# Router logits computed with the router weights stationary, in two column halves of one PSUM bank, then summed and turned back by a small matmul

A Trainium2 kernel in raw Bass, reviewed for correctness before it was run.

## The reference

~~~python
import jax
import jax.numpy as jnp
from jax import lax
import numpy as np
D_MODEL = 2048
BATCH = 1
SEQ = 512
DEPTH = 1
CHUNK = 64
WINDOW = 128
WIN_CHUNKS = WINDOW // CHUNK
HEAD_DIM = 64
ATTN_WIDTH = D_MODEL // 2
N_Q_HEADS = ATTN_WIDTH // HEAD_DIM
N_KV_HEADS = 2
Q_PER_KV = N_Q_HEADS // N_KV_HEADS
KV_WIDTH = N_KV_HEADS * HEAD_DIM
POOL_WIDTH = D_MODEL - ATTN_WIDTH
POOL_WINDOWS = (2, 4, 8, 16)
N_POOL_GROUPS = len(POOL_WINDOWS)
POOL_GROUP = POOL_WIDTH // N_POOL_GROUPS
MIX_WIDTH = ATTN_WIDTH + POOL_WIDTH
MIX_IN = ATTN_WIDTH + 2 * KV_WIDTH + POOL_WIDTH
N_MEM = 256
X_HEADS = 4
X_HEAD_DIM = 128
X_WIDTH = X_HEADS * X_HEAD_DIM
N_GROUPS = 4
EXPERTS_PER_GROUP = 8
N_EXPERTS = N_GROUPS * EXPERTS_PER_GROUP
TOP_K = 2
D_FF_EXPERT = D_MODEL // 4
MOE_BLOCK = 128
EPS = 1e-6
NEG_INF = -1e30
kernel_name = "hybrid_swa_pool_memxattn_hmoe"
def rmsnorm(x, g):
    x32 = x.astype(jnp.float32)
    y = x32 * lax.rsqrt(jnp.mean(x32 * x32, axis=-1, keepdims=True) + EPS)
    return (y * g.astype(jnp.float32)).astype(x.dtype)
def alibi_slopes(n):
    return 2.0 ** (-8.0 * jnp.arange(1, n + 1, dtype=jnp.float32) / n)
def chunk_shift(t, n):
    if n == 0:
        return t
    pad = [(0, 0)] * t.ndim
    pad[1] = (n, 0)
    return jnp.pad(t, pad)[:, : t.shape[1]]
def sliding_window_attention(q, k, v, q_g, k_g, sinks):
    B, S, _ = q.shape
    nc = S // CHUNK
    q = rmsnorm(q.reshape(B, S, N_Q_HEADS, HEAD_DIM), q_g)
    k = rmsnorm(k.reshape(B, S, N_KV_HEADS, HEAD_DIM), k_g)
    v = v.reshape(B, S, N_KV_HEADS, HEAD_DIM)
    qc = q.reshape(B, nc, CHUNK, N_KV_HEADS, Q_PER_KV, HEAD_DIM)
    kc = k.reshape(B, nc, CHUNK, N_KV_HEADS, HEAD_DIM)
    vc = v.reshape(B, nc, CHUNK, N_KV_HEADS, HEAD_DIM)
    kb = jnp.concatenate([chunk_shift(kc, n) for n in range(WIN_CHUNKS - 1, -1, -1)], axis=2)
    vb = jnp.concatenate([chunk_shift(vc, n) for n in range(WIN_CHUNKS - 1, -1, -1)], axis=2)
    scores = jnp.einsum('bcqkgd,bcskd->bkgcqs', qc, kb,
                        preferred_element_type=jnp.float32) * (HEAD_DIM ** -0.5)
    i = jnp.arange(CHUNK)[:, None]
    slot = jnp.arange(WINDOW)[None, :]
    dist = jnp.abs(i + (WINDOW - CHUNK) - slot).astype(jnp.float32)
    slopes = alibi_slopes(N_Q_HEADS).reshape(N_KV_HEADS, Q_PER_KV)
    bias = -slopes[:, :, None, None] * dist
    src_chunk = jnp.arange(nc)[:, None] - (WIN_CHUNKS - 1) + slot // CHUNK
    valid = (src_chunk >= 0)[None, None, None, :, None, :]
    scores = jnp.where(valid, scores + bias[None, :, :, None], NEG_INF)
    sink = sinks.astype(jnp.float32).reshape(N_KV_HEADS, Q_PER_KV)[None, :, :, None, None, None]
    sink = jnp.broadcast_to(sink, scores.shape[:-1] + (1,))
    probs = jax.nn.softmax(jnp.concatenate([scores, sink], axis=-1), axis=-1)[..., :WINDOW]
    out = jnp.einsum('bkgcqs,bcskd->bcqkgd', probs.astype(vb.dtype), vb)
    return out.reshape(B, S, ATTN_WIDTH)
def multiscale_pool(u, pool_w, pool_scale):
    B, S, _ = u.shape
    ug = u.reshape(B, S, N_POOL_GROUPS, POOL_GROUP).astype(jnp.float32)
    cs = jnp.cumsum(ug, axis=1)
    count = jnp.arange(1, S + 1, dtype=jnp.float32)
    outs = []
    for gi, w in enumerate(POOL_WINDOWS):
        c = cs[:, :, gi]
        lag = jnp.pad(c[:, : S - w], ((0, 0), (w, 0), (0, 0)))
        mean = (c - lag) / jnp.minimum(count, float(w))[None, :, None]
        outs.append(mean - ug[:, :, gi])
    d = jnp.stack(outs, axis=2).astype(u.dtype)
    y = jnp.einsum('bsgc,gce->bsge', d, pool_w)
    return y.reshape(B, S, POOL_WIDTH) * pool_scale
def memory_cross_attention(h, mem_n, xq_w, xkv_w, xq_g, xk_g, xo_w):
    B, S, _ = h.shape
    M = mem_n.shape[1]
    q = rmsnorm((h @ xq_w).reshape(B, S, X_HEADS, X_HEAD_DIM), xq_g)
    k, v = jnp.split(mem_n @ xkv_w, 2, axis=-1)
    k = rmsnorm(k.reshape(B, M, X_HEADS, X_HEAD_DIM), xk_g)
    v = v.reshape(B, M, X_HEADS, X_HEAD_DIM)
    s = jnp.einsum('bqhd,bmhd->bhqm', q, k, preferred_element_type=jnp.float32) * (X_HEAD_DIM ** -0.5)
    p = jax.nn.softmax(s, axis=-1).astype(v.dtype)
    o = jnp.einsum('bhqm,bmhd->bqhd', p, v).reshape(B, S, X_WIDTH)
    return o @ xo_w
def hierarchical_moe(h, rg_w, rg_b, re_w, re_b, w_gate, w_up, w_down):
    B, S, D = h.shape
    T = B * S
    ht = h.reshape(T, D)
    g_logits = (ht @ rg_w).astype(jnp.float32) + rg_b.astype(jnp.float32)
    g_prob = jax.nn.softmax(g_logits, axis=-1)
    g_sel = jnp.argmax(g_logits, axis=-1)
    g_gate = jnp.take_along_axis(g_prob, g_sel[:, None], axis=-1)
    e_all = jnp.einsum('td,gde->tge', ht, re_w).astype(jnp.float32) + re_b.astype(jnp.float32)
    e_logits = jnp.take_along_axis(e_all, g_sel[:, None, None], axis=1)[:, 0]
    top_v, top_i = lax.top_k(e_logits, TOP_K)
    gate = g_gate * jax.nn.softmax(top_v, axis=-1)
    eid = g_sel[:, None] * EXPERTS_PER_GROUP + top_i
    A = T * TOP_K
    eid_f = eid.reshape(A).astype(jnp.int32)
    tok_f = jnp.repeat(jnp.arange(T, dtype=jnp.int32), TOP_K)
    gate_f = gate.reshape(A)
    order = jnp.argsort(eid_f)
    eid_s, tok_s, gate_s = eid_f[order], tok_f[order], gate_f[order]
    counts = jnp.bincount(eid_f, length=N_EXPERTS).astype(jnp.int32)
    start = jnp.cumsum(counts) - counts
    padded = (counts + MOE_BLOCK - 1) // MOE_BLOCK * MOE_BLOCK
    pad_end = jnp.cumsum(padded)
    pad_start = pad_end - padded
    dest = pad_start[eid_s] + (jnp.arange(A, dtype=jnp.int32) - start[eid_s])
    P = A + N_EXPERTS * MOE_BLOCK
    n_blocks = P // MOE_BLOCK
    slot_tok = jnp.zeros((P,), jnp.int32).at[dest].set(tok_s)
    slot_gate = jnp.zeros((P,), gate_s.dtype).at[dest].set(gate_s)
    blk_start = jnp.arange(n_blocks, dtype=jnp.int32) * MOE_BLOCK
    blk_expert = jnp.minimum(jnp.searchsorted(pad_end, blk_start, side='right'), N_EXPERTS - 1)
    xs = ht[slot_tok].reshape(n_blocks, MOE_BLOCK, D)
    def expert_block(args):
        xb, e = args
        return (jax.nn.silu(xb @ w_gate[e]) * (xb @ w_up[e])) @ w_down[e]
    ys = lax.map(expert_block, (xs, blk_expert)).reshape(P, D)
    ys = ys * slot_gate[:, None].astype(ys.dtype)
    out = jax.ops.segment_sum(ys, slot_tok, num_segments=T)
    return out.reshape(B, S, D)
def setup_inputs(seed: int = 0) -> dict:
    key = jax.random.key(seed)
    ks = jax.random.split(key, 25)
    f32 = jnp.float32
    nrm = lambda k, shape, scale: jax.random.normal(k, shape, f32) * scale
    gain = lambda k, shape: 1.0 + 0.02 * jax.random.normal(k, shape, f32)
    L = DEPTH
    return {
        "x": nrm(ks[0], (BATCH, SEQ, D_MODEL), 1.0),
        "mem": nrm(ks[1], (BATCH, N_MEM, D_MODEL), 1.0),
        "mix_norm_g": gain(ks[2], (L, D_MODEL)),
        "w_in": nrm(ks[3], (L, D_MODEL, MIX_IN), D_MODEL ** -0.5),
        "q_norm_g": gain(ks[4], (L, HEAD_DIM)),
        "k_norm_g": gain(ks[5], (L, HEAD_DIM)),
        "sink_logits": nrm(ks[6], (L, N_Q_HEADS), 0.5),
        "pool_w": nrm(ks[7], (L, N_POOL_GROUPS, POOL_GROUP, POOL_GROUP), POOL_GROUP ** -0.5),
        "pool_scale": gain(ks[8], (L, POOL_WIDTH)),
        "w_out": nrm(ks[9], (L, MIX_WIDTH, D_MODEL), MIX_WIDTH ** -0.5),
        "xattn_norm_g": gain(ks[10], (L, D_MODEL)),
        "mem_norm_g": gain(ks[11], (L, D_MODEL)),
        "xq_w": nrm(ks[12], (L, D_MODEL, X_WIDTH), D_MODEL ** -0.5),
        "xkv_w": nrm(ks[13], (L, D_MODEL, 2 * X_WIDTH), D_MODEL ** -0.5),
        "xq_norm_g": gain(ks[14], (L, X_HEAD_DIM)),
        "xk_norm_g": gain(ks[15], (L, X_HEAD_DIM)),
        "xo_w": nrm(ks[16], (L, X_WIDTH, D_MODEL), X_WIDTH ** -0.5),
        "ffn_norm_g": gain(ks[17], (L, D_MODEL)),
        "router_group_w": nrm(ks[18], (L, D_MODEL, N_GROUPS), D_MODEL ** -0.5),
        "router_group_b": nrm(ks[19], (L, N_GROUPS), 0.01),
        "router_expert_w": nrm(ks[20], (L, N_GROUPS, D_MODEL, EXPERTS_PER_GROUP), D_MODEL ** -0.5),
        "router_expert_b": nrm(ks[21], (L, N_GROUPS, EXPERTS_PER_GROUP), 0.01),
        "expert_w_gate": nrm(ks[22], (L, N_EXPERTS, D_MODEL, D_FF_EXPERT), D_MODEL ** -0.5),
        "expert_w_up": nrm(ks[23], (L, N_EXPERTS, D_MODEL, D_FF_EXPERT), D_MODEL ** -0.5),
        "expert_w_down": nrm(ks[24], (L, N_EXPERTS, D_FF_EXPERT, D_MODEL), D_FF_EXPERT ** -0.5),
    }
def reference(x, mem, mix_norm_g, w_in, q_norm_g, k_norm_g, sink_logits, pool_w, pool_scale,
              w_out, xattn_norm_g, mem_norm_g, xq_w, xkv_w, xq_norm_g, xk_norm_g, xo_w,
              ffn_norm_g, router_group_w, router_group_b, router_expert_w, router_expert_b,
              expert_w_gate, expert_w_up, expert_w_down):
    for l in range(DEPTH):
        h = rmsnorm(x, mix_norm_g[l])
        proj = h @ w_in[l]
        q, k, v, u = jnp.split(proj, [ATTN_WIDTH, ATTN_WIDTH + KV_WIDTH,
                                      ATTN_WIDTH + 2 * KV_WIDTH], axis=-1)
        a = sliding_window_attention(q, k, v, q_norm_g[l], k_norm_g[l], sink_logits[l])
        p = multiscale_pool(u, pool_w[l], pool_scale[l])
        x = x + jnp.concatenate([a, p], axis=-1) @ w_out[l]
        h = rmsnorm(x, xattn_norm_g[l])
        x = x + memory_cross_attention(h, rmsnorm(mem, mem_norm_g[l]), xq_w[l], xkv_w[l],
                                       xq_norm_g[l], xk_norm_g[l], xo_w[l])
        h = rmsnorm(x, ffn_norm_g[l])
        x = x + hierarchical_moe(h, router_group_w[l], router_group_b[l], router_expert_w[l],
                                 router_expert_b[l], expert_w_gate[l], expert_w_up[l],
                                 expert_w_down[l])
    return x
_drawn_inputs = setup_inputs
def setup_inputs(seed=0):
    import zlib
    import numpy as np
    out = dict(_drawn_inputs(seed))
    spreads = {}
    factors = {'mix_norm_g': 2.712,
     'q_norm_g': 6.319,
     'k_norm_g': 8.0,
     'sink_logits': 3.421,
     'xattn_norm_g': 8.0,
     'mem_norm_g': 5.878,
     'xq_norm_g': 5.533,
     'xk_norm_g': 8.0,
     'router_group_b': 32.384,
     'router_expert_b': 47.192,
     'ffn_norm_g': 8.0}
    for name, (base, spread) in spreads.items():
        noise = np.random.default_rng([zlib.crc32(name.encode()), seed]).standard_normal(out[name].shape)
        drawn = base * np.exp(spread * noise) if base else spread * noise
        out[name] = jnp.asarray(drawn.astype(out[name].dtype))
    for name, factor in factors.items():
        out[name] = (out[name] * factor).astype(out[name].dtype)
    return out
~~~

## The kernel before

This version passed the check below.

Parts that the change does not touch are left out, as marked.

~~~python
from contextlib import ExitStack
import concourse.bass as bass
from concourse import mybir
P = 128
F32 = mybir.dt.float32
I32 = mybir.dt.int32
F32R = mybir.dt.float32r
ALU = mybir.AluOpType
ACT = mybir.ActivationFunctionType
AX = mybir.AxisListType.X
ds = bass.ds
D = 2048
S = 512
NT = S // P
KD = D // P
HD = 64
NH = 16
CHUNK = 64
WIN = 3 * CHUNK
QKV = 1280
NCT = 18
NM = 256
XW = 512
XH = 4
XD = 128
POOLT = 8
NG, EPG = 4, 8
NE = NG * EPG
FF = 512
KF = FF // P
EPS = 1e-6
NEG = -1e30
SLOTS = 64
MORE = -(-S // SLOTS) - 1
NOVER = 2 * ((2 * S // (SLOTS + 1) + 1) // 2)
NBLK = NE + NOVER
TCOL = NBLK + 2
ABSENT = 1024
ROUND = 1.5 * 2.0 ** 29
CHK = 2048
TURN_BANKS = (2, 3, 6, 7)
POOL_BANKS = (4, 6, 7)
SCORE_BANKS = (0, 2, 1, 3)
LAST_BANKS = (6, 2, 6, 2, 4, 6, 2, 4)
NSLOT = 12
EXTRA = 3
NA = 4
NCOL = NG + NE
def hybrid_block(nc, x, mem, mix_norm_g, w_in, q_norm_g, k_norm_g, sink_logits, pool_w, pool_scale,
# ... lines 50 to 52 left out
    hn_dram = nc.dram_tensor("normed_rows", (S, D), F32, kind="Internal").ap()
    with ExitStack() as ctx:
        def sb(name, shape, dt=F32):
            return ctx.enter_context(nc.sbuf_tensor(name, shape, dt))
        def sem(name):
            return ctx.enter_context(nc.semaphore(name))
        with ExitStack() as shared:
            shared.enter_context(nc.sbuf_tensor("slots_0_1", [P, 2 * CHK], F32))
            in_hi = shared.enter_context(nc.sbuf_tensor("w_in_high", [P, 2, KD // 2, P], F32R))
            in_lo = shared.enter_context(nc.sbuf_tensor("w_in_low", [P, 2, KD // 2, P], F32R))
            att_lo = shared.enter_context(nc.sbuf_tensor("attention_low", [P, KD // 2, S], F32R))
            w_hi = shared.enter_context(nc.sbuf_tensor("weight_high", [P, 4, 2, 512], F32R))
            w_lo = shared.enter_context(nc.sbuf_tensor("weight_low", [P, 4, 2, 512], F32R))
            top = shared.enter_context(nc.sbuf_tensor("slots_10_11", [P, 2, CHK], F32R))
        ring = sb("weight_ring", [P, NSLOT * CHK])
        with nc.sbuf_tensor("normed_low", [P, NT, KD, P], F32R) as h_lo:
            pass
        X = sb("residual", [P, NT, D])
        with nc.sbuf_tensor("mix_high", [P, KD, S], F32R) as mix_hi:
            pass
        with ExitStack() as shared:
            shared.enter_context(nc.sbuf_tensor("below_last_y_low", [P, 6144], F32))
            last_lo = shared.enter_context(nc.sbuf_tensor("last_y_low", [P, 4, 512], F32R))
        H = sb("transposed_acts", [P, KD, S])
        with ExitStack() as shared:
            shared.enter_context(nc.sbuf_tensor("below_y", [P, D], F32))
            last_hi = shared.enter_context(nc.sbuf_tensor("last_y_high", [P, 4, 512], F32R))
            y_hi = shared.enter_context(nc.sbuf_tensor("y_high", [P, 4, 512], F32R))
            spread = shared.enter_context(nc.sbuf_tensor("spread", [P, S], F32R))
            shared.enter_context(nc.sbuf_tensor("ramp_of_tokens", [P, S], F32))
            last_spread = shared.enter_context(nc.sbuf_tensor("last_spread", [P, S], F32R))
        with nc.sbuf_tensor("pool_low", [P, KD // 2, S], F32R) as pool_lo:
            pass
        PB = sb("proj_buffer", [P, NCT * S])
        with ExitStack() as shared:
            tri_r = shared.enter_context(nc.sbuf_tensor("lower_triangle", [P, P], F32R))
            ones_r = shared.enter_context(nc.sbuf_tensor("ones_rounded", [P, P], F32R))
            M_r = shared.enter_context(nc.sbuf_tensor("picks_of_token", [P, NT + 1, NE], F32R))
            P_r = shared.enter_context(nc.sbuf_tensor("slot_of_pick", [P, 2 * NT, SLOTS], F32R))
            shared.enter_context(nc.sbuf_tensor("below_block_tokens", [P, 96], F32))
            Bv_r = shared.enter_context(nc.sbuf_tensor("block_tokens", [P, 2 * NT, TCOL], F32R))
        with nc.sbuf_tensor("y_low", [P, 4, 512], F32R) as y_lo:
            pass
        kx = sb("memory_keys_T", [P, XH, NM])
        vx = sb("memory_values", [P, NM // P, XW])
        ident = sb("identity", [P, P])
        ones = sb("ones", [P, P])
        blk = sb("head_blocks", [P, P])
        NGR = 4 * KD + POOLT + 4
        gT = sb("gains_T", [P, NGR])
        gF = sb("ffn_gain_by_row", [P, KD])
        stat = sb("norm_stats", [P, 3, 14])
        psq = sb("square_parts", [P, 2, NT, 4])
        eps = sb("eps", [P, 1])
        sink = sb("sink", [P, NH])
        rbias = sb("router_bias", [P, NCOL])
        sm = sb("softmax_stats", [P, 6, 8])
        qstat = sb("query_stats", [P, 3, NT, XH])
        cols = sb("slot_columns", [P, 1], I32)
        io = sb("ramp64", [P, 64])
        io64 = sb("ramp64_by_64", [P, 64])
        tok = sb("token_ids", [P, NT])
        ps = ctx.enter_context(nc.psum_tensor("ps", [P, 8, 512], F32))
        def slot(s):
            return ring[:, s * CHK:(s + 1) * CHK]
        hs = PB[:, 0:2 * D].rearrange("p (b d) -> p b d", b=2)
        proj = PB[:, :].rearrange("p (c s) -> p c s", s=S)
        qx = PB[:, 4096:6144].rearrange("p (h s) -> p h s", s=S)
        SX = PB[:, 6144:8192].rearrange("p (b n) -> p b n", b=2)
        wr = PB[:, 8192:8192 + KD * NCOL].rearrange("p (k c) -> p k c", c=NCOL)
        tri = PB[:, 8768:8896]
        tokf = PB[:, 8960:8960 + TCOL]
        gate = PB[:, 9024:9024 + TCOL]
        meta = PB[0:1, 9088:9088 + NOVER + 1].bitcast(I32)
        tramp = PB[:, 6656:7168]
        L = vx[:, :, :].rearrange("p m n -> p (m n)")[:, 512:512 + NT * (NG + 1) * EPG].rearrange("p (t c) -> p t c", t=NT)
        guT = ps[:, 1, :].rearrange("p (f n) -> p f n", n=P)
        whole = PB[:, 4096:5120].rearrange("p (b n) -> p b n", b=2)
        unused = PB[:, 5120:7168]
        vB = PB[:, 4096:5120].rearrange("p (e t c) -> p e t c", e=2, t=NT)
        spare = PB[:, 4096:6144].rearrange("p (t n) -> p t n", n=512)
        Hf = H[:, :, :].rearrange("p k s -> p (k s)")
        PTX = slot(7)[:, 0:1024]
        qn = slot(7)[:, 1024:1536].rearrange("p (h n) -> p h n", n=XD)
        junk = slot(7)[:, 1536:2048]
        xsT = Hf[:, 0:KD * P].rearrange("p (k n) -> p k n", n=P)
        extra = [[PB[:, 2048:4096]], [Hf[:, 4096:6144]], [Hf[:, 6144:8192]], [Hf[:, 3072:4096], PB[:, 7168:8192]]]
        first_up = [PB[:, 4096:6144], kx[:, :, :].rearrange("p h n -> p (h n)"), vx[:, :, :].rearrange("p m n -> p (m n)")]
        act_t = Hf[:, 2048:2048 + KF * SLOTS]
        last_act_t = Hf[:, 3072:3072 + KF * SLOTS]
# ... lines 143 to 158 left out
        PT = scr[:, 4608:6144].rearrange("p (j n) -> p j n", n=384)
# ... lines 160 to 170 left out
        CUT = 3
# ... lines 172 to 174 left out
        G_MIX, G_XAT, G_MEM, G_FFN = 0, KD, 2 * KD, 3 * KD
        G_POOL = 4 * KD
        G_Q, G_K, G_XQ, G_XK = (G_POOL + POOLT + j for j in range(4))
# ... lines 178 to 185 left out
        small_in = sem("small_in")
        consts = sem("consts")
        eps_set = sem("eps_set")
        gain_turned = sem("gain_turned")
# ... lines 190 to 252 left out
        xq_root = sem("xq_root")
        q_scaled = sem("q_scaled")
        q_turned = sem("q_turned")
        qx_ready = sem("qx_ready")
        xs_done = sem("xscores_done")
        xmax_done = sem("xmax_done")
        xexp_done = sem("xexp_done")
        xp_ready = sem("xprobs_ready")
        xp_turned = sem("xprobs_turned")
        xpt_dve = sem("xpt_dve")
        xpt_act = sem("xpt_act")
        xo_part = sem("xo_part")
        oT_ready = sem("oT_ready")
        o_hi_ready = sem("o_high_ready")
        xo_hi_ready = sem("xo_high_ready")
        xo_lo_ready = sem("xo_low_ready")
        logits_done = sem("logits_done")
        gmax_done = sem("gmax_done")
        gexp_done = sem("gexp_done")
        logits_ready = sem("logits_ready")
        logits_padded = sem("logits_padded")
        top_done = sem("top_done")
        texp_done = sem("texp_done")
        rounded_ready = sem("rounded_consts_ready")
        picks = sem("picks")
        ranks = sem("ranks")
        slot_onehot = sem("slot_onehot")
        block_onehot = sem("block_onehot")
        gates_onehot = sem("gates_onehot")
# ... lines 282 to 315 left out
        OUT_ORDER = (2, 3, 0, 1)
# ... lines 317 to 319 left out
        SEQ_K = len(early)
        KV_CUT = (1, 2, 3, 5, 6, 7)
        SEQ_Q = SEQ_K + 1
        SEQ_V = SEQ_Q + 8
        SEQ_U = SEQ_V + 1
        for n, ct in enumerate([8] + list(range(8)) + list(range(9, NCT))):
            early.append((n % 2, w_in_v[:, :, ct * P:(ct + 1) * P], P))
        HALVES_IN = 2 * NCT
        SEQ_POOL = len(early)
        early.append((0, pool_v, 256))
        SEQ_OUT = len(early)
# ... lines 331 to 333 left out
        SEQ_XQ = len(early)
        for c in range(4):
            early.append((c, xq_v[:, 4 * c:4 * c + 4, :], XW))
        SEQ_XO = len(early)
        for c in range(4):
            early.append((8 + c, xo_v[:, c:c + 1, :], D))
        UE = SEQ_XO - 1
# ... lines 341 to 347 left out
        def chunk(n, width):
            return slot(early[n][0]).rearrange("p (k n) -> p k n", n=width)
        def chunk_landed(eng, n):
            eng.wait_ge(landed[early[n][0]], 16 * (loads_before[n] + 1))
# ... lines 352 to 374 left out
        def head_at(n):
            return 8 * (n // 8) + 2 * (n % 4) + (n % 8) // 4
        WINDOW = (((0, WIN, 0),), ((0, CHUNK, P), (CHUNK, P, 0)))
        block = ctx.enter_context(nc.Block())
# ... lines 379 to 381 left out
        def expert_unit(e, u):
            if u < 4:
                return (gate_v, up_v)[u % 2][ds(e, 1), :, u // 2, :].rearrange("e p m -> p (e m)")
            return down_v[ds(e, 1), :, u - 4, :].rearrange("e p m -> p (e m)")
        LAST_UNITS = [(e, u) for e in (NE - 2, NE - 1) for u in range(4)]
        LAST_UNITS += [(e, 4 + half) for half in range(2) for e in (NE - 2, NE - 1)]
        last_down_v = expert_w_down[0].rearrange("e (p f) n -> e p f n", f=KF)
        def part_of(i):
            return i % NT, i // NT
        def unit_slot(u):
            return (4, 0, 2, 6, 8, 10)[u]
        def unit(u):
            return ring[:, unit_slot(u) * CHK:(unit_slot(u) + 2) * CHK]
        grow = PB[0:NGR, 8192:8192 + P]
        @block.sync
        def _(sp):
# ... lines 398 to 436 left out
            load_extra(0)
            sp.wait_ge(logits_done, 1)
            load_extra(1)
            load_extra(2)
# ... lines 441 to 503 left out
        def _(pool):
# ... lines 505 to 509 left out
            g = nc.gpsimd
            g.memset(ones[:, :], 1.0).then_inc(consts, 1)
            g.memset(eps[:, :], EPS).then_inc(eps_set, 1)
            link(g.iota(io[:, :], pattern=[[1, 64]], base=0, channel_multiplier=0,
                        allow_small_or_imprecise_dtypes=True))
            link(g.iota(tok[:, :], pattern=[[P, NT]], base=0, channel_multiplier=1,
                        allow_small_or_imprecise_dtypes=True))
            link(g.tensor_scalar(io64[:, :], io[:, :], float(SLOTS), None, ALU.mult))
            link(g.tensor_scalar(tok[:, :], tok[:, :], -float(ABSENT), None, ALU.add))
            link(g.memset(ident[:, :], 0.0))
            g.affine_select(out=ident[:, :], in_=ident[:, :], compare_op=ALU.not_equal, fill=1.0, base=0,
                            pattern=[[-1, P]], channel_multiplier=1).then_inc(consts, 1)
            link(g.memset(blk[:, :], 0.0))
            g.memset(blk[0:HD, 0:HD], 1.0).then_inc(consts, 1)
            g.memset(blk[HD:P, HD:P], 1.0).then_inc(consts, 1)
            pool.wait_ge(gain_in, 16 * 9)
            pool.dma_start(sink[:, :], sink_logits[0:1, :].broadcast_to([P, NH])).then_inc(small_in, 16)
            pool.dma_start(rbias[:, NE:NCOL], router_group_b[0:1, :].broadcast_to([P, NG])).then_inc(small_in, 16)
            pool.dma_start(rbias[:, 0:NE], router_expert_b.rearrange("l g e -> l (g e)").broadcast_to([P, NE])
                           ).then_inc(small_in, 16)
            pool.dma_start(gF[:, :], ffn_norm_g[0].rearrange("(p k) -> p k", k=KD)).then_inc(small_in, 16)
            for i in range(6):
                part = (slice(4 * (i // 2) + 4, 4 * (i // 2) + 8), slice(i % 2 * P, (i % 2 + 1) * P))
                pool.wait_ge(mem_hi_ready, i + 1)
                g.tensor_tensor(mem_lo[:, part[0], part[1]], memT[:, part[0], part[1]], mem_hi[:, part[0], part[1]].bitcast(F32),
# ... lines 535 to 546 left out
            g.iota(cnt16, pattern=[[1, 16]], base=1, channel_multiplier=0,
                   allow_small_or_imprecise_dtypes=True).then_inc(ramp_in, 1)
            link(g.iota(mask, pattern=[[-1, WIN]], base=CHUNK, channel_multiplier=1,
                        allow_small_or_imprecise_dtypes=True))
            link(g.tensor_scalar(dist, mask, -1.0, 0.0, ALU.mult, ALU.max))
            link(g.tensor_scalar(mask, mask, 0.0, None, ALU.max))
# ... lines 553 to 569 left out
            for h in range(NH):
                slope = 2.0 ** (-8.0 * (head_at(h) + 1) / NH)
                part = before[h % 2][0:CHUNK, h // 2, :]
                link(g.iota(part, pattern=[[-1, CHUNK]], base=CHUNK, channel_multiplier=1,
                            allow_small_or_imprecise_dtypes=True))
                g.tensor_scalar(part, part, -slope, None, ALU.mult).then_inc(bias_reset, 1)
            pool.wait_ge(ramp_ready, 1)
# ... lines 577 to 596 left out
            for grp in range(NG):
                pool.dma_start(wr[:, :, grp * EPG:(grp + 1) * EPG],
                               router_expert_w[0, grp].rearrange("(p k) e -> p k e", k=KD)).then_inc(router_in, 16)
            pool.dma_start(wr[:, :, NE:NCOL], router_group_w[0].rearrange("(p k) e -> p k e", k=KD)).then_inc(router_in, 16)
            for t in range(NT):
                pool.wait_ge(rows_ready, 4 * t + 4)
# ... lines 603 to 627 left out
            g.iota(tramp, pattern=[[1, S]], base=0, channel_multiplier=0,
                   allow_small_or_imprecise_dtypes=True).then_inc(tramp_ready, 1)
            gather(1)
            with pool.Fori(2, NE // 2 + 1) as it:
# ... lines 632 to 639 left out
        def _(act):
# ... lines 641 to 749 left out
            for m in range(2):
                a.activation(vx[:, m, :], ps[:, 6 + m, :], ACT.Copy).then_inc(vx_ready, 1)
            act.wait_ge(kx_ready, 2)
            tile_high(2, 0)
# ... lines 754 to 970 left out
        def _(dve):
# ... lines 972 to 1206 left out
            def scale_rows(t):
                T = 6 + t
# ... lines 1209 to 1215 left out
            def query_scaled(t):
# ... lines 1217 to 1220 left out
                v.tensor_tensor(qn, ps[:, 4 + t % 2, :].rearrange("p (h n) -> p h n", n=XD),
                                wide(qstat[:, 2, t, :].unsqueeze(2), P, XH, XD), ALU.mult).then_inc(q_scaled, 1)
            def query_out(t):
                dve.wait_ge(q_turned, t + 1)
# ... lines 1225 to 1245 left out
                                mix_hi[:, 0:CUT, t * P:(t + 1) * P].bitcast(F32), ALU.subtract).then_inc(oT_ready, 1)
            def xo_low(c):
                dve.wait_ge(xo_hi_ready, c + 1)
                v.tensor_tensor(xo_lo[c], slot(8 + c), xo_hi[c].bitcast(F32), ALU.subtract).then_inc(xo_lo_ready, 1)
            def add_cross(t):
                for n in range(4):
                    dve.wait_ge(o_done, 12 + 4 * t + n + 1)
                    xs_ = X[:, t, n * 512:(n + 1) * 512]
                    v.tensor_tensor(xs_, ps[:, n % 2, :], xs_, ALU.add).then_inc(x_added, 1)
            def row_scale(t):
                dve.wait_ge(root_done, 10 + t + 1)
                v.reciprocal(stat[:, 2, 10 + t:11 + t], stat[:, 1, 10 + t:11 + t]).then_inc(rstd_done, 1)
            def router_turned(t, part):
                for m in part:
                    b = (m + 2) % 4
                    dve.wait_ge(h_turned, (10 + t) * 4 + m + 1)
                    v.tensor_tensor(H[:, 4 * b:4 * b + 4, t * P:(t + 1) * P], ps[:, b, :].rearrange("p (k n) -> p k n", n=P),
                                    wide(gF[:, 4 * b:4 * b + 4].unsqueeze(2), P, 4, P), ALU.mult).then_inc(hT_ready, 1)
            add_part(3, 0)
            scale_rows(0)
            add_part(3, 1)
            scale_rows(1)
            add_part(3, 2)
            turned(6, H, 0, G_XAT)
            scale_rows(2)
# ... lines 1271 to 1285 left out
            xmax(1)
            query_scaled(2)
            xnorm(1)
            add_cross(0)
            probs_out(1)
            query_out(2)
            values_out(1)
            xmax(2)
            xnorm(2)
            sum_parts(10, 1)
            row_scale(0)
            query_scaled(3)
            probs_out(2)
            query_out(3)
            values_out(2)
            xmax(3)
            xnorm(3)
            add_cross(1)
            probs_out(3)
            sum_parts(11, 1)
            router_turned(0, range(2))
            row_scale(1)
            router_turned(0, range(2, 4))
            values_out(3)
            add_cross(2)
            router_turned(1, range(1))
            sum_parts(12, 1)
            router_turned(1, range(1, 2))
            row_scale(2)
            router_turned(1, range(2, 4))
            add_cross(3)
            router_turned(2, range(1))
            sum_parts(13, 1)
            router_turned(2, range(1, 2))
            row_scale(3)
            router_turned(2, range(2, 4))
            router_turned(3, range(4))
            r = rq
            dve.wait_ge(logits_done, 1)
            dve.wait_ge(logits_padded, 1)
            v.tensor_tensor(L[:, :, 0:NCOL], ps[:, 4, 0:NT * NCOL].rearrange("p (t c) -> p t c", c=NCOL),
                            wide(rbias[:, :].unsqueeze(1), P, NT, NCOL), ALU.add).then_inc(logits_ready, 1)
            dve.wait_ge(logits_ready, 1)
            sets = NT * (NG + 1)
            ramp_e = wide(io[:, 0:EPG].unsqueeze(1), P, sets, EPG)
            def first_of(vals, best, pick):
                best, ti = best.rearrange("p t s -> p (t s)"), r["ti"].rearrange("p t s -> p (t s)")
                link(v.tensor_reduce(best, vals, AX, ALU.max))
                link(v.tensor_tensor(pick, vals, wide(best.unsqueeze(2), P, sets, EPG), ALU.is_equal))
                link(v.scalar_tensor_tensor(out=r["cand"], in0=pick, scalar=-64.0, in1=ramp_e, op0=ALU.mult, op1=ALU.add))
# ... lines 1336 to 1341 left out
            def of_groups(name):
                return r[name].rearrange("p (t s) e -> p t s e", s=NG + 1)[:, :, 0:NG, :]
            gh = r["h1"].rearrange("p (t s) e -> p t s e", s=NG + 1)[:, :, NG, 0:NG]
            gh_e = wide(gh.unsqueeze(3), P, NT, NG, EPG)
# ... lines 1346 to 1350 left out
            v.tensor_reduce(r["dt"], r["dtg"], AX, ALU.add).then_inc(top_done, 1)
            v.tensor_tensor(r["gs"], L[:, :, NE:NCOL], wide(r["m1"][:, :, NG].unsqueeze(2), P, NT, NG),
                            ALU.subtract).then_inc(gmax_done, 1)
            for k in range(2):
# ... lines 1355 to 1357 left out
            R = ps[:, 5, 0:NT * NE].rearrange("p (t e) -> p t e", e=NE)
# ... lines 1359 to 1486 left out
            with dve.If(more > 0):
# ... lines 1488 to 1491 left out
                for half in range(2):
                    add_parts(4 * NBLK - 8, half, last=True)
        @block.tensor
        def _(pe):
            mm, turn = nc.tensor.matmul, nc.tensor.transpose
            def keep_busy(n):
                for _ in range(n):
                    mm(ps[:, 7, 0:P], ones[:, :], ident[:, :], start=True, stop=True)
            pe.wait_ge(consts, 4)
            keep_busy(12)
            pe.wait_ge(gain_in, 16 * 9)
            turn(ps[:, 7, 0:NGR], PB[0:NGR, 8192:8192 + P], ident[0:NGR, 0:NGR]).then_inc(gain_turned, 1)
            def turn_tile(T, rows, first):
                pe.wait_ge(front_scaled, T + 1)
# ... lines 1506 to 1564 left out
            for b in range(2):
                mm(ps[:, b, :], ones[:, :], sqm[:, b * 512:(b + 1) * 512], start=True, stop=True).then_inc(xk_ss, 1)
            memory_values(1)
            pe.wait_ge(xk_root, 2)
# ... lines 1569 to 1588 left out
            def head_sums(n, bank, b):
                pe.wait_ge(q_sq, n + 1)
                mm(ps[:, bank, :], blk[:, :], sq[:, b, :], start=True, stop=True).then_inc(q_ss, 1)
            pe.wait_ge(vx_ready, 2)
            col_tile(0, 7)
# ... lines 1594 to 1651 left out
            for tt in range(NT):
                ins = turn(ps[:, 6, tt * P:(tt + 1) * P], vTp[:, tt * P:(tt + 1) * P], ident[:, :])
            ins.then_inc(v_turned, 1)
            for tt in range(NT):
                ins = turn(ps[0:CHUNK, 7, tt * P:(tt + 1) * P], vTp[:, tt * P + P:tt * P + P + CHUNK], ident[:, :])
            ins.then_inc(v_turned, 1)
            u_tile(0)
# ... lines 1659 to 1668 left out
            for m in range(8):
# ... lines 1670 to 1674 left out
                for kk in range(2):
                    ins = mm(ps[:, POOL_BANKS[m % 3], :], w[:, 2 * g + kk, (m % 2) * P:(m % 2 + 1) * P],
                             proj[:, 10 + 2 * g + kk, :], start=(kk == 0), stop=(kk == 1))
                ins.then_inc(pool_done if m < 7 else used, 1)
# ... lines 1679 to 1683 left out
            def out_products(n, t, u):
# ... lines 1685 to 1688 left out
                for kk in range(2):
# ... lines 1690 to 1693 left out
                    for part, (m_, w_) in enumerate(((high_k, w_hi), (high_k, w_lo), (low, w_hi))):
                        ins = mm(ps[:, 4 * (n % 2) + t, :], m_, w_[:, r, kk, :],
                                 start=(u % 8 == 0 and kk == 0 and part == 0), stop=(u % 8 == 7 and kk == 1 and part == 2))
                        if half == 1 and t == 0 and kk == 0 and part == 0:
                            ins.then_inc(used, 1)
                return ins
            def turn_scaled(t):
                T = 6 + t
                pe.wait_ge(rows_scaled, t + 1)
                for b in range(4):
                    pe.wait_ge(hT_ready, T * 4 + (b - 3))
                    for k in range(4 * b, 4 * b + 4):
                        ins = turn(ps[:, b, (k % 4) * P:(k % 4 + 1) * P], hs[:, t % 2, k * P:(k + 1) * P], ident[:, :])
                    ins.then_inc(h_turned, 1)
            for n in range(4):
# ... lines 1709 to 1730 left out
            def queries(t):
                pe.wait_ge(hT_ready, 28 + 4 * t)
                if t >= 2:
                    pe.wait_ge(q_scaled, t - 1)
                for c in range(4):
                    if t == 0:
# ... lines 1737 to 1741 left out
                    for kk in range(4):
                        k = 4 * c + kk
                        ins = mm(ps[:, 4 + t % 2, :], H[:, k, t * P:(t + 1) * P], w[:, kk, :],
                                 start=(k == 0), stop=(k == KD - 1))
                    if t == NT - 1 and c < 3:
                        ins.then_inc(used, 1)
                ins.then_inc(xq_done, 1)
            def turn_queries(t):
                pe.wait_ge(q_scaled, t + 1)
                if t == 0:
                    pe.wait_ge(hT_ready, 40)
                else:
                    pe.wait_ge(qx_ready, t)
                for h in range(XH):
                    ins = turn(ps[:, 2, h * P:(h + 1) * P], qn[:, h, :], ident[:, :])
                ins.then_inc(q_turned, 1)
            def xscores(t):
# ... lines 1759 to 1764 left out
                for h in range(XH):
                    ins = mm(ps[:, 6 + h // 2, (h % 2) * NM:(h % 2 + 1) * NM], qx[:, h, t * P:(t + 1) * P],
                             kx[:, h, :], start=True, stop=True, skip_group_check=True)
                ins.then_inc(xs_done, 1)
            def xturn(t):
                pe.wait_ge(xp_ready, t + 1)
                for n in range(8):
                    ins = turn(ps[:, 6 + n // 4, (n % 4) * P:(n % 4 + 1) * P],
                               SX[:, t % 2, n * P:(n + 1) * P], ident[:, :])
                    if n % 4 == 3:
                        ins.then_inc(xp_turned, 1)
            def xvalues(t):
# ... lines 1777 to 1782 left out
                for h in range(XH):
                    for m in range(2):
                        ins = mm(ps[:, 3, h * P:(h + 1) * P], vx[:, m, h * P:(h + 1) * P],
                                 PTX[:, (2 * h + m) * P:(2 * h + m + 1) * P], start=(m == 0), stop=(m == 1),
                                 skip_group_check=True)
                ins.then_inc(xo_part, 1)
            def cross_out(t):
                pe.wait_ge(oT_ready, t + 1)
                for n in range(4):
# ... lines 1792 to 1794 left out
                    for c in range(CUT):
                        if t == 0 and n == 0:
                            pe.wait_ge(xo_lo_ready, c + 1)
                        mm(ps[:, n % 2, :], mix_hi[:, c, part], xo_hi[c][:, cols], start=(c == 0), stop=False)
                        mm(ps[:, n % 2, :], mix_hi[:, c, part], xo_lo[c][:, cols], start=False, stop=False)
                        mm(ps[:, n % 2, :], mix_hi[:, XH + c, part], xo_hi[c][:, cols], start=False, stop=False)
                    if t == 0 and n == 0:
                        chunk_landed(pe, SEQ_XO + CUT)
                    ins = mm(ps[:, n % 2, :], H[:, CUT, part], slot(8 + CUT)[:, cols], start=False, stop=True)
                    ins.then_inc(o_done, 1)
            def turn_router(t, summed, part):
                pe.wait_ge(qx_ready, XH)
                pe.wait_ge(oT_ready, min(summed + 1, NT))
                for m in part:
                    b = (m + 2) % 4
                    pe.wait_ge(rows_ready, 4 * t + m + 1)
                    if m == 2:
                        pe.wait_ge(x_added, 16 + 4 * summed)
                    pe.wait_ge(hT_ready, (10 + t) * 4 + (m - 3))
                    for k in range(4 * b, 4 * b + 4):
                        ins = turn(ps[:, b, (k % 4) * P:(k % 4 + 1) * P], hs[:, t % 2, k * P:(k + 1) * P], ident[:, :])
                    ins.then_inc(h_turned, 1)
            def logits(t, part):
                if t == 0:
                    pe.wait_ge(router_in, 16 * (NG + 1))
                    pe.wait_ge(q_scaled, NT)
                for m in part:
                    b = (m + 2) % 4
                    pe.wait_ge(hT_ready, (10 + t) * 4 + m + 1)
                    for k in range(4 * b, 4 * b + 4):
                        ins = mm(ps[:, 4, t * NCOL:(t + 1) * NCOL], H[:, k, t * P:(t + 1) * P], wr[:, k, :],
                                 start=(m == 0 and k == 4 * b), stop=(m == 3 and k == 4 * b + 3), skip_group_check=True)
                return ins
            queries(0)
            turn_scaled(2)
            turn_scaled(3)
            queries(1)
            turn_queries(0)
            xscores(0)
            queries(2)
            xturn(0)
            turn_queries(1)
            xvalues(0)
            xscores(1)
            cross_out(0)
# ... lines 1840 to 1842 left out
            xscores(2)
            queries(3)
            xturn(2)
            turn_queries(3)
            xvalues(2)
            xscores(3)
            cross_out(1)
            xturn(3)
            turn_router(0, 2, range(4))
            xvalues(3)
            logits(0, range(4))
            cross_out(2)
            turn_router(1, 3, range(4))
            logits(1, range(4))
            cross_out(3)
            turn_router(2, 4, range(4))
            logits(2, range(4))
            turn_router(3, 4, range(2))
            logits(3, range(1))
            turn_router(3, 4, range(2, 3))
            logits(3, range(1, 2))
            turn_router(3, 4, range(3, 4))
            logits(3, range(2, 4)).then_inc(logits_done, 1)
            keep_busy(10)
            pe.wait_ge(rounded_ready, 3)
            pe.wait_ge(picks, 1)
            mm(ps[:, 5, 0:(NT + 1) * NE], tri_r[:, :], M_r[:, :, :].rearrange("p t e -> p (t e)"), start=True, stop=False,
               skip_group_check=True)
            for t in range(NT):
                later = NT - t
                ins = mm(ps[:, 5, (t + 1) * NE:(NT + 1) * NE].rearrange("p (t e) -> p t e", e=NE), ones_r[:, :],
                         M_r[:, t, :].unsqueeze(1).broadcast_to([P, later, NE]), start=False, stop=(t == NT - 1),
                         skip_group_check=True)
            ins.then_inc(ranks, 1)
            keep_busy(14)
            pe.wait_ge(slot_onehot, 1)
            pe.wait_ge(block_onehot, 1)
            for n in range(2 * NT):
                ins = mm(ps[0:SLOTS, 4, 0:TCOL], P_r[:, n, :], Bv_r[:, n, :], start=(n == 0), stop=(n == 2 * NT - 1))
            ins.then_inc(tokens_done, 1)
            keep_busy(4)
            pe.wait_ge(gates_onehot, 1)
            for n in range(2 * NT):
                ins = mm(ps[0:SLOTS, 5, 0:TCOL], P_r[:, n, :].bitcast(F32), rq["Bw"][:, n, :], start=(n == 0),
                         stop=(n == 2 * NT - 1))
            ins.then_inc(gates_done, 1)
            def turn_rows(pair, between=None):
# ... lines 1890 to 1893 left out
                for q in range(4):
                    if q == 2 and between is not None:
                        between()
                    for k in range(4 * q, 4 * q + 4):
                        ins = turn(ps[:, TURN_BANKS[q], (k % 4) * P:(k % 4 + 1) * P],
                                   hs[:, 0, k * P:(k + 1) * P], ident[:, :])
                    ins.then_inc(xs_turned, 1)
            def expert_landed(b, u):
# ... lines 1902 to 1915 left out
            def gate_up_weights(b, u, kk):
                if isinstance(b, int) and b == EXTRA and u < 2:
                    parts = extra[2 * u + kk // 4]
                    each = 4 // len(parts)
                    return parts[kk % 4 // each].rearrange("p (k n) -> p k n", n=FF)[:, kk % each, :]
                if isinstance(b, int) and b == 0 and u == 3:
                    part = first_up[0 if kk < 4 else kk // 2 - 1].rearrange("p (k n) -> p k n", n=FF)
                    return part[:, kk if kk < 4 else kk % 2, :]
                return unit(u).rearrange("p (k n) -> p k n", n=FF)[:, kk, :]
            def spread_matmuls(i, bank, onehot, high, low, start=True, stop=True):
                t, side = part_of(i)
                for y in (high, low):
                    for n in range(2):
                        ins = mm(ps[:, bank + n, :], onehot[:, t * P:(t + 1) * P], y[:, 2 * side + n, :],
                                 start=(start and y is high), stop=(stop and y is low))
                return ins
            def spread_parts(before, half, last=False):
                for i in range(4 * half, 4 * half + 4):
# ... lines 1934 to 1939 left out
            def last_pair(blocks):
                pe.wait_ge(y_dve, 2 * blocks)
                pe.wait_ge(spread_ready, blocks // 2)
                for half in range(2):
                    spread_parts(0, half, last=True)
            def gate_up(b, par, place=None, between=None):
                if par == 0:
                    pe.wait_ge(xsT_ready, b * 2 + 4)
                wait_past(pe, gu_copied, b)
                for c in range(2):
                    if c == 1 and between is not None:
                        between()
                    for kk in range(8):
                        k = 8 * c + kk
                        for side in range(2):
# ... lines 1955 to 1959 left out
                            if place == 4 and c == 1 and kk == 4:
                                pe.wait_ge(last_pieces_in[side], 16)
                            ins = mm(ps[side * SLOTS:(side + 1) * SLOTS, 0, :], xsT[:, k, par * SLOTS:(par + 1) * SLOTS],
                                     gate_up_weights(e, u, kk), start=(k == 0), stop=(k == KD - 1), skip_group_check=True)
                            if isinstance(b, int) and b == 0 and c == 0 and kk == 3:
                                ins.then_inc(first_used, 1)
                            if kk == 7:
                                ins.then_inc(used, 1)
            def turn_gu(b):
                pe.wait_ge(gu_copied, b + 1)
                for f in range(KF):
                    ins = turn(guT[:, f, :], gu[:, f * P:(f + 1) * P], ident[:, :])
                ins.then_inc(gu_turned, 1)
            def down(b, place=None):
                pe.wait_ge(act_ready, b + 1)
                wait_past(pe, y_dve, b * 2)
                for f in range(KF):
# ... lines 1977 to 1982 left out
                    for n in (0, 2, 1, 3):
                        half = slice(n // 2 * SLOTS, (n // 2 + 1) * SLOTS)
                        ins = mm(ps[half, 4 + n % 2, :], act_t[:, f * SLOTS:(f + 1) * SLOTS],
                                 w[:, n * 512:(n + 1) * 512], start=(f == 0), stop=(f == KF - 1), skip_group_check=True)
                    if f % 2 == 1:
                        ins.then_inc(used, 1)
# ... lines 1989 to 2083 left out
_INS = ['x', 'mem', 'mix_norm_g', 'w_in', 'q_norm_g', 'k_norm_g', 'sink_logits', 'pool_w', 'pool_scale', 'w_out',
# ... lines 2085 to 2087 left out
_OUTS = [((1, S, D), 'float32')]
def kernel(**inputs):
# ... lines 2090 to 2095 left out
    for name in _INS:
        a = _np.ascontiguousarray(inputs[name])
        arrays[f"in_{name}_dram"] = a
        args.append(nc.dram_tensor(f"in_{name}_dram", a.shape, _mybir.dt.from_np(a.dtype), kind="ExternalInput").ap())
    for i, (shape, dtype) in enumerate(_OUTS):
        dt = _mybir.dt.from_np(_np.dtype(dtype))
        args.append(nc.dram_tensor(f"out_{i}_dram", shape, dt, kind="ExternalOutput").ap())
# ... lines 2103 to 2107 left out
~~~

## The change

The router product used each token tile as the stationary operand and streamed only 36 columns of router weights. The change makes the weights stationary and streams 128 tokens. Even and odd contraction blocks go to partitions 0–35 and 64–99 of bank 5, so two column tiles of the array can work side by side. The vector engine copies each token tile's halves to SBUF, and a matmul against a constant `fold` matrix adds the halves and returns the logits to token-major layout in bank 4, where the rest of the router expects them.

~~~diff
--- before.py
+++ after.py
@@ -96,8 +96,9 @@
         kx = sb("memory_keys_T", [P, XH, NM])
         vx = sb("memory_values", [P, NM // P, XW])
         ident = sb("identity", [P, P])
         ones = sb("ones", [P, P])
+        fold = sb("fold_of_halves", [P, NCOL])
         blk = sb("head_blocks", [P, P])
         NGR = 4 * KD + POOLT + 4
         gT = sb("gains_T", [P, NGR])
         gF = sb("ffn_gain_by_row", [P, KD])
@@ -125,8 +126,9 @@
         gate = PB[:, 9024:9024 + TCOL]
         meta = PB[0:1, 9088:9088 + NOVER + 1].bitcast(I32)
         tramp = PB[:, 6656:7168]
         L = vx[:, :, :].rearrange("p m n -> p (m n)")[:, 512:512 + NT * (NG + 1) * EPG].rearrange("p (t c) -> p t c", t=NT)
+        LT = [vx[:, 1, 256 + j * P:256 + (j + 1) * P] for j in range(2)]
         guT = ps[:, 1, :].rearrange("p (f n) -> p f n", n=P)
         whole = PB[:, 4096:5120].rearrange("p (b n) -> p b n", b=2)
         unused = PB[:, 5120:7168]
         vB = PB[:, 4096:5120].rearrange("p (e t c) -> p e t c", e=2, t=NT)
@@ -265,8 +267,12 @@
         oT_ready = sem("oT_ready")
         o_hi_ready = sem("o_high_ready")
         xo_hi_ready = sem("xo_high_ready")
         xo_lo_ready = sem("xo_low_ready")
+        bank_cleared = sem("logit_bank_cleared")
+        halves_done = sem("logit_halves_done")
+        halves_out = sem("logit_halves_out")
+        folded = sem("logits_folded")
         logits_done = sem("logits_done")
         gmax_done = sem("gmax_done")
         gexp_done = sem("gexp_done")
         logits_ready = sem("logits_ready")
@@ -518,8 +524,10 @@
             link(g.tensor_scalar(tok[:, :], tok[:, :], -float(ABSENT), None, ALU.add))
             link(g.memset(ident[:, :], 0.0))
             g.affine_select(out=ident[:, :], in_=ident[:, :], compare_op=ALU.not_equal, fill=1.0, base=0,
                             pattern=[[-1, P]], channel_multiplier=1).then_inc(consts, 1)
+            pool.wait_ge(consts, 2)
+            link(g.tensor_tensor(fold[:, :], ident[:, 0:NCOL], ident[:, SLOTS:SLOTS + NCOL], ALU.add))
             link(g.memset(blk[:, :], 0.0))
             g.memset(blk[0:HD, 0:HD], 1.0).then_inc(consts, 1)
             g.memset(blk[HD:P, HD:P], 1.0).then_inc(consts, 1)
             pool.wait_ge(gain_in, 16 * 9)
@@ -1254,8 +1262,13 @@
                     v.tensor_tensor(xs_, ps[:, n % 2, :], xs_, ALU.add).then_inc(x_added, 1)
             def row_scale(t):
                 dve.wait_ge(root_done, 10 + t + 1)
                 v.reciprocal(stat[:, 2, 10 + t:11 + t], stat[:, 1, 10 + t:11 + t]).then_inc(rstd_done, 1)
+            def logits_out(t):
+                dve.wait_ge(halves_done, t + 1)
+                if t >= 2:
+                    dve.wait_ge(folded, t - 1)
+                v.tensor_copy(LT[t % 2], ps[:, 5, t * P:(t + 1) * P]).then_inc(halves_out, 1)
             def router_turned(t, part):
                 for m in part:
                     b = (m + 2) % 4
                     dve.wait_ge(h_turned, (10 + t) * 4 + m + 1)
@@ -1294,8 +1307,9 @@
             xnorm(2)
             sum_parts(10, 1)
             row_scale(0)
             query_scaled(3)
+            v.memset(ps[:, 5, :], 0.0).then_inc(bank_cleared, 1)
             probs_out(2)
             query_out(3)
             values_out(2)
             xmax(3)
@@ -1306,21 +1320,25 @@
             router_turned(0, range(2))
             row_scale(1)
             router_turned(0, range(2, 4))
             values_out(3)
+            logits_out(0)
             add_cross(2)
             router_turned(1, range(1))
             sum_parts(12, 1)
             router_turned(1, range(1, 2))
             row_scale(2)
             router_turned(1, range(2, 4))
+            logits_out(1)
             add_cross(3)
             router_turned(2, range(1))
             sum_parts(13, 1)
             router_turned(2, range(1, 2))
             row_scale(3)
             router_turned(2, range(2, 4))
+            logits_out(2)
             router_turned(3, range(4))
+            logits_out(3)
             r = rq
             dve.wait_ge(logits_done, 1)
             dve.wait_ge(logits_padded, 1)
             v.tensor_tensor(L[:, :, 0:NCOL], ps[:, 4, 0:NT * NCOL].rearrange("p (t c) -> p t c", c=NCOL),
@@ -1816,16 +1834,21 @@
                     ins.then_inc(h_turned, 1)
             def logits(t, part):
                 if t == 0:
                     pe.wait_ge(router_in, 16 * (NG + 1))
-                    pe.wait_ge(q_scaled, NT)
+                    pe.wait_ge(bank_cleared, 1)
                 for m in part:
                     b = (m + 2) % 4
                     pe.wait_ge(hT_ready, (10 + t) * 4 + m + 1)
-                    for k in range(4 * b, 4 * b + 4):
-                        ins = mm(ps[:, 4, t * NCOL:(t + 1) * NCOL], H[:, k, t * P:(t + 1) * P], wr[:, k, :],
-                                 start=(m == 0 and k == 4 * b), stop=(m == 3 and k == 4 * b + 3), skip_group_check=True)
-                return ins
+                    for j in range(4):
+                        k, side = 4 * b + j, j % 2
+                        ins = mm(ps[side * SLOTS:side * SLOTS + NCOL, 5, t * P:(t + 1) * P], wr[:, k, :], H[:, k, t * P:(t + 1) * P],
+                                 start=(m == 0 and j < 2), stop=(m == 3 and j >= 2), skip_group_check=True)
+                    if m == 3:
+                        ins.then_inc(halves_done, 1)
+            def fold_logits(t):
+                pe.wait_ge(halves_out, t + 1)
+                return mm(ps[:, 4, t * NCOL:(t + 1) * NCOL], LT[t % 2], fold[:, :], start=True, stop=True)
             queries(0)
             turn_scaled(2)
             turn_scaled(3)
             queries(1)
@@ -1851,19 +1874,23 @@
             turn_router(0, 2, range(4))
             xvalues(3)
             logits(0, range(4))
             cross_out(2)
+            fold_logits(0).then_inc(folded, 1)
             turn_router(1, 3, range(4))
             logits(1, range(4))
             cross_out(3)
+            fold_logits(1).then_inc(folded, 1)
             turn_router(2, 4, range(4))
             logits(2, range(4))
             turn_router(3, 4, range(2))
             logits(3, range(1))
+            fold_logits(2)
             turn_router(3, 4, range(2, 3))
             logits(3, range(1, 2))
             turn_router(3, 4, range(3, 4))
-            logits(3, range(2, 4)).then_inc(logits_done, 1)
+            logits(3, range(2, 4))
+            fold_logits(3).then_inc(logits_done, 1)
             keep_busy(10)
             pe.wait_ge(rounded_ready, 3)
             pe.wait_ge(picks, 1)
             mm(ps[:, 5, 0:(NT + 1) * NE], tri_r[:, :], M_r[:, :, :].rearrange("p t e -> p (t e)"), start=True, stop=False,
~~~

## The check

The check is the build for the chip, then a run in the instruction-level simulator with its race detector on. The run must end, and the outputs must be finite and agree with the reference within bounds. The ways it can end:

A. it passes
B. a data race: two accesses to the same memory (SBUF, PSUM or DRAM) that nothing orders, a PSUM bank conflict among them
C. a semaphore race: a wait that different increments can meet, or an increment or clear that is not ordered with a wait and can change what the wait sees
D. deadlock or hang: instructions wait on each other for ever, whether the build finds the cycle, the simulator stops, or the run times out
E. NaN or inf turns up in an output or on the way
F. wrong values: finite, but they differ from the reference by more than the check allows
G. a read of memory that was never written or still holds another tile's data, or an access out of bounds
H. the build refuses the kernel: no space, an operand or instruction that the hardware rules do not allow, or a check of the builder such as low-precision accumulation
I. the chip stops the program with an error

## The review, before the run

**Algebra.** `fold` is `ident[:, 0:NCOL] + ident[:, SLOTS:SLOTS + NCOL]`, so row p has a one in column c when p = c or p = 64 + c. `LT.T @ fold` therefore gives token rows by 36 columns, both halves added. With `k, side = 4 * b + j, j % 2`, each k is used once. `start` falls on j = 0 and 1 of m = 0, and `stop` on j = 2 and 3 of m = 3, one per side. Only fp32 summation order changes.

**Unwritten rows of bank 5.** The copy reads 128 partitions, but matmuls write only 0–35 and 64–99. `v.memset(ps[:, 5, :], 0.0)` fills the rest. The Trainium skill's PSUM page says a starting matmul clears written-bits, not data, so these zeros survive. The two sides occupy quadrants 0–1 and 2–3, so neither start disturbs the other's open group.

**Bank 5, earlier users.** `queries(3)` wrote it and `query_scaled(3)` reads it on DVE just before the memset. PE waits for `bank_cleared` before `logits(0)`. The memset follows that read on the same engine without a wait, but this is write-after-read on an in-order engine, not a read of fresh data.

**Bank 5, DVE read against the next PE write.** The same bank is shared by all t, so each copy must finish before the next tile is written.
- `fold_logits(0)` waits `halves_out` 1 before `logits(1)`, and `fold_logits(1)` waits 2 before `logits(2)`.
- `logits(3, range(1))` precedes `fold_logits(2)`, so that wait does not help. It does wait `hT_ready` (10+3)*4+1 = 53. `router_turned(2, …)` ends at 52; the 53rd increment comes from `router_turned(3, …)`, issued after `logits_out(2)` on DVE. The copy is therefore finished.
- The ranks matmul comes after `fold_logits(3)`, which waits `halves_out` 4.

**Bank 4.** Its last earlier reader is `query_scaled(2)`. Dropping `pe.wait_ge(q_scaled, NT)` loses nothing, because `turn_queries(3)` already waited for `q_scaled` 4. Each fold is a closed group over its own 36 columns. DVE reads the bank after `logits_done`, now on the last fold.

**LT storage.** Flat columns of `vx` are 768–895 and 896–1023. `L` takes 512–671. The aliases before `kx` put `Bv_r` at bytes 4096–5696 from the base of `kx`, which is `vx` columns 0–399. No overlap. `xvalues(3)` reads all of `vx`, but precedes `logits(0)` on PE, and `logits_out(0)` waits `halves_done` 1. `y_lo` and `first_up` cover all of `vx`, including `L` and `Bv_r`, so they must already come after the routing.

**LT reuse.** `logits_out(2)` waits `folded` 1 and `logits_out(3)` waits 2; exactly folds 0 and 1 increment it. `halves_done` gets one increment per t, four in all, since only the last piece of t = 3 contains m = 3.

**Deadlock.** `logits_out(0)` needs `logits(0)`, whose inputs (`router_turned(0)`, `bank_cleared`) are earlier on DVE. `cross_out(2)` may need `add_cross(2)`, but PE has already issued `logits(0)` by then. The same order holds for t = 1. For t = 3, `router_turned(3)` at m = 2 needs a turn issued after `fold_logits(2)`, whose copy precedes it on DVE. No cycle.

**fold constant.** Pool waits `consts` 2, so `ident` is complete, and links the add before the `blk` memsets that bring `consts` to 4. PE waits for 4.

**Space and shapes.** The persistent tensors add up to about 212,224 bytes per partition; `fold` adds 144, against about 208 KiB usable by the skill's SBUF page. It fits, tightly. A 36-row output at partition 64 fits a 64-wide column tile, as in `gate_up`.

**Least trust.** The unwaited memset behind `query_scaled(3)` comes first. Next is the t = 3 overlap, ordered only through `hT_ready` and DVE order. The fold matmuls also omit `skip_group_check`, but every one opens and closes its group.

Chances: A 81%, B 7%, C 1%, D 2%, E 1%, F 2%, G 1%, H 4%, I 1%.
Forecast: A

## The result

The version failed with a data race.

~~~text
RaceCondition: Single-core race (core 0)
WRITE(ps) without proper synchronization with prior op READ(ps) which is DVE instruction #375, but this WRITE is only synchronized with DVE instructions through #374.
Prior Instruction I-2595 : DVE TensorTensor wait:S[q_turned]>=3 out=[dt.float32@weight_ring_set+15360:[[24576, 128], [1, 512]]] in=[dt.float32@ps_set+2560:[[4096, 128], [1, 512]], dt.float32@query_stats_set+44:[[48, 128], [1, 4], [0, 128]]] op=AluOpType.mult  update:S[q_scaled]++1
Current Instruction I-2596 : DVE Memset out=[dt.float32@ps_set+2560:[[4096, 128], [1, 512]]] mode=Const constant=0  update:S[logit_bank_cleared]++1
~~~

## The repair

A later version passed the same check. Against the failing version:

~~~diff
--- before.py
+++ after.py
@@ -1302,20 +1302,21 @@
             add_cross(0)
             probs_out(1)
             query_out(2)
             values_out(1)
             xmax(2)
             xnorm(2)
             sum_parts(10, 1)
             row_scale(0)
             query_scaled(3)
+            probs_out(2)
+            dve.wait_ge(q_scaled, NT)
             v.memset(ps[:, 5, :], 0.0).then_inc(bank_cleared, 1)
-            probs_out(2)
             query_out(3)
             values_out(2)
             xmax(3)
             xnorm(3)
             add_cross(1)
             probs_out(3)
             sum_parts(11, 1)
             router_turned(0, range(2))
             row_scale(1)
~~~

## Why

The racing pair is two neighbouring lines of the vector engine's program:

- `query_scaled(3)`
- `v.memset(ps[:, 5, :], 0.0).then_inc(bank_cleared, 1)`

**Which instructions these are.** The last step of `query_scaled(t)` is a `v.tensor_tensor` from `ps[:, 4 + t % 2, :]` into `qn`, with `.then_inc(q_scaled, 1)`. The numbers in the message fix t.

- The output is `weight_ring_set+15360`. Slot 7 starts at 7 × 2048 = 14336, and `qn` begins 1024 further on.
- The input statistic is `query_stats_set+44`. For `qstat[:, 2, t, :]` in a `[P, 3, NT, XH]` tensor the offset is 32 + 4t, so t = 3.
- The PSUM operand is `ps_set+2560`, which is 5 × 512. That is bank 5, as 4 + 3 % 2 says.

The memset writes the same 512 words, from the same offset.

**Order of events.** I-2595 reads bank 5 and raises `q_scaled` on completion. I-2596 is next on the same engine. Its line carries no wait, and the message prints none for it. The write is therefore synchronized with vector instructions through #374, while the read is #375. Issue order alone did not count as an ordering of this pair for the check, although it is a write after a read.

The waits added on the tensor engine do not bear on this pair. `pe.wait_ge(bank_cleared, 1)` orders the router matmuls after the memset. It says nothing about the memset and the read before it.

**The repair.** The line that supplies the missing order is `dve.wait_ge(q_scaled, NT)`, placed directly before the memset. `q_scaled` rises once per call of `query_scaled`, so the value NT = 4 is reached only when the call with t = 3 has completed. That call comes earlier in the same program, so this wait cannot block for ever.

This is a real ordering and not a silencing. The increment hangs on the reading instruction itself, and the Trainium skill's page "PSUM — Partial Sum Buffer" says such updates fire on completion.

The move of `probs_out(2)` ahead of the memset is a different matter. It puts other vector work between the read and the wait, so the wait has less to wait for. Whether the wait alone in the old place would pass is not run. Whether the move alone would pass is also not run, and the body of `probs_out` is left out.

The repair changes nothing else. The two column halves, `fold`, `LT`, the `halves_done`, `halves_out` and `folded` counts and the bank 4 folds all passed the check as written. The deletion of `pe.wait_ge(q_scaled, NT)` from `logits` stayed deleted, so it was not the cause.

**Not settled.** The message shows one finding and no output values, so those of the failing version are not known. Instruction #374 is not identified by what is printed.

## On a chip

Harm on a chip is not shown: the skill's page "VectorE: DVE Perf Modes" measures stale data for a read after a write between two unwaited Vector instructions, but gives no measurement for a write after a read. It describes an engine that drains after every operation before the next one starts, yet also says that a next op that is not held starts earlier. If the memset did overtake the read, zeros would enter `qn` for the last token tile and give wrong values with no error.

## The review in hindsight

The step that went wrong is "The memset follows that read on the same engine without a wait, but this is write-after-read on an in-order engine, not a read of fresh data." The review found the exact pair and the missing wait, and even ranked "The unwaited memset behind `query_scaled(3)`" as the place of least trust. It then assumed that the race detector takes program order on one engine as an ordering for write-after-read, and left B at 7%.

Nothing in the printed code supported that assumption. The kernel orders some of its own same-engine steps explicitly: `dve.wait_ge(logits_ready, 1)` waits for an increment the vector engine itself has just made, and the change has `pool.wait_ge(consts, 2)` on the engine that raised `consts`. Those are reads after writes, so they do not settle a write after a read, but they show that issue order was not taken for granted. The two lines stand next to each other with nothing left out between them, and `q_scaled` was already on the reading instruction, so the missing edge was visible before any run.

The other closures, among them bank 5 against the next tile's matmul, the `LT` reuse and the space count, are consistent with the repaired version passing without changes there.

## What to carry to other kernels

When a change gives a buffer a new writer, list every earlier reader, including those on the writer's own engine, and find what orders each pair, such as a semaphore wait or an explicit drain. In this case the race detector did not accept program order on one engine for a write after a read of the same PSUM words. If the reading instruction already raises a semaphore, check whether a wait before the write can name a count that cannot be reached until that instruction has completed. A wait on another engine, such as `pe.wait_ge(bank_cleared, 1)` here, does not by itself order the writer behind the reader.
